# A change to a kernel

A Trainium2 kernel in raw Bass. Each change is traced through the code before it is run; then its result is given, and at the end why.

## The inputs

From the reference program:

~~~python
D_MODEL = 1024
BATCH = 1
SEQ = 512
DEPTH = 2
D_FF = 2816
N_SUB = 3
W_A = D_MODEL // 2
W_B = D_MODEL // 2
H_A = 8
DH_A = W_A // H_A
G_B = 8
DG_B = W_B // G_B
CONV_A = 4
CONV_B = 31
LRU_C = 8.0
W_C = D_MODEL
H_C = 8
DH_C = W_C // H_C
CHUNK = 128
EPS = 1e-6
_first_inputs = first_inputs
_narrow_inputs = first_inputs
GRID_W = 64
CTX_LEN = 256
N_EVEN = (DEPTH + 1) // 2
N_ODD = DEPTH // 2
RWKV_HEAD = 64
RWKV_HEADS = (3 * D_MODEL // 4) // RWKV_HEAD
RWKV_W = RWKV_HEADS * RWKV_HEAD
LORA_W = 64
LORA_A = 64
FOUR_GROUPS = 4
FOUR_W = D_MODEL - RWKV_W
FOUR_GROUP_W = FOUR_W // FOUR_GROUPS
MIX_W = RWKV_W + FOUR_W
N_SHIFT = 3 * RWKV_W + 2 * LORA_W + 2 * LORA_A
EVEN_IN = N_SHIFT + RWKV_W + 2 * FOUR_W
RWKV_GN_EPS = 64e-5
RET_HEADS = 8
RET_HEAD = D_MODEL // RET_HEADS
RET_W = RET_HEADS * RET_HEAD
ODD_IN = 4 * RET_W
RET_CHUNK = 128
ROPE_BASE = 10000.0
_drawn_inputs = setup_inputs
def setup_inputs(seed=0):
    out = dict(first_inputs(seed))
    for name, value in second_inputs(seed + 1).items():
        if name != "x":
            out[name + "_2"] = value
    return out
def setup_inputs(seed=0):
    import zlib
    import numpy as np
    out = dict(_drawn_inputs(seed))
    spreads = {}
    factors = {'ev_w2_2': 7.648,
     'ev_a2_2': 4.03,
     'ev_r_k_2': 3.781,
     'ev_lnx_g_2': 11.574,
     'ev_lnx_b_2': 28.88,
     'norm_post_2': 2.675}
    for name, (base, spread) in spreads.items():
        noise = np.random.default_rng([zlib.crc32(name.encode()), seed]).standard_normal(out[name].shape)
        drawn = base * np.exp(spread * noise) if base else spread * noise
        out[name] = __import__('jax').numpy.asarray(drawn.astype(out[name].dtype))
    for name, factor in factors.items():
        out[name] = (out[name] * factor).astype(out[name].dtype)
    return out
~~~

## The kernel

This version passes the check below. Parts that the changes do not touch are left out, as marked.

~~~python
from contextlib import ExitStack, contextmanager
import numpy as np
import concourse.bass as bass
from concourse import mybir
F32 = mybir.dt.float32
F32R = mybir.dt.float32r
ALU = mybir.AluOpType
ACT = mybir.ActivationFunctionType
AX = mybir.AxisListType
P = 128
D = 1024
DB = D // P
# ... lines 13 to 33 left out
class Names:
    def __init__(self, **values):
        self.values = values
    def __getattr__(self, name):
        return self.values[name]
# ... lines 39 to 70 left out
for _page, _rows in enumerate(PARAM_PAGES):
# ... lines 72 to 75 left out
    assert _r <= P
# ... lines 77 to 162 left out
def weights_sp(sp, K, index, ahead=True):
# ... lines 164 to 199 left out
def split_all(pool, K, phase, tiles, ahead=0):
# ... lines 201 to 210 left out
def multiply(pe, K, seg, i, s, j, tiles, outs, moving, first=True, last=True, before=None):
# ... lines 212 to 272 left out
def norm_pe(pe, N, K, banks, width, carried=False):
# ... lines 274 to 286 left out
def norm_dve(dve, N, K, banks, width, carried=False):
# ... lines 288 to 299 left out
def pre_act(act, K, S, mods, carried=False):
# ... lines 301 to 310 left out
def pre_dve(dve, K, S, mods, gain, banks, carried=False):
# ... lines 312 to 345 left out
def post_dve(dve, K, S, mods, gain, res, banks, after_pre=True, pre_count=None, before=None):
# ... lines 347 to 373 left out
def post_pool(pool, K, S, mods, after_pre=True):
# ... lines 375 to 446 left out
def quick_post_dve(dve, K, S, gate, gain, res, before=None):
# ... lines 448 to 517 left out
    ins.then_inc(S.y_ready, 1)
    act.wait_ge(S.post.ssq_done, 1)
    wide_roots_act(act, K, sums).then_inc(S.post.std_ready, 1)
def wide_post_pe(pe, K, S, sums):
    pe.wait_ge(S.post.ssq_added, DB - 1)
    wide_sums_pe(pe, K, sums, K.ssq, True, False)
    pe.wait_ge(S.post.sq_ready, DB)
    wide_sums_pe(pe, K, sums, K.sq[:, (DB - 1) % 2], False, True).then_inc(S.post.ssq_done, 1)
    pe.wait_ge(S.post.rstd_ready, 1)
    wide_spread_pe(pe, K).then_inc(S.post.spread, 1)
def wide_post_dve(dve, K, S, gates, gain, banks):
    for n, gate in enumerate(gates):
        dve.tensor_tensor(K.fac[:, n], gate, gain, ALU.mult).then_inc(S.fac_ready, 1)
    for b in range(DB - 1):
        squares_dve(dve, S.post, K, b, TOK)
    dve.wait_ge(S.post.std_ready, 1)
    dve.reciprocal(K.roots[0:96, :], K.roots[0:96, :]).then_inc(S.post.rstd_ready, 1)
    dve.wait_ge(S.fac_ready, 2)
    dve.wait_ge(S.y_ready, DB)
    dve.wait_ge(S.post.spread, 1)
    for b in range(DB):
        own, slot = b % 2, (b // 2) % 2
        if b >= 4:
            dve.wait_ge((S.x_even, S.x_odd)[own], b // 2 - 1)
            if own:
                dve.wait_ge(S.c_odd, b // 2 - 1)
        lat = banks[slot][:] if own else K.sq[:, slot, LAT]
        con = (K.ssq, K.var)[slot][:, 0:CTX] if own else K.sq[:, slot, CON]
        dve.scalar_tensor_tensor(lat, S.y[:, b, LAT], K.fac[:, 0, b:b + 1], K.spread[0][:], ALU.mult, ALU.mult)
        dve.scalar_tensor_tensor(con, S.y[:, b, CON], K.fac[:, 1, b:b + 1], K.spread[1][:, 0:CTX], ALU.mult,
                                 ALU.mult).then_inc(S.scaled, 1)
        if own:
            dve.wait_ge(S.scaled, b + 1)
            dve.tensor_tensor(K.x[:, b, :], K.x[:, b, :], lat, ALU.add).then_inc(S.x_odd, 1)
def wide_post_pool(pool, K, S):
    for b in range(DB):
        slot = (b // 2) % 2
        pool.wait_ge(S.scaled, b + 1)
        if b % 2:
            pool.tensor_tensor(K.xc[:, b, :], K.xc[:, b, :], (K.ssq, K.var)[slot][:, 0:CTX], ALU.add).then_inc(S.c_odd, 1)
        else:
            pool.tensor_tensor(K.x[:, b, :], K.x[:, b, :], K.sq[:, slot, LAT], ALU.add)
            pool.tensor_tensor(K.xc[:, b, :], K.xc[:, b, :], K.sq[:, slot, CON], ALU.add).then_inc(S.x_even, 1)
def wide_carry_act(act, K, S, sums):
    for b in range(DB):
        act.wait_ge((S.x_even, S.x_odd)[b % 2], b // 2 + 1)
        if b % 2:
            act.wait_ge(S.c_odd, b // 2 + 1)
        act.activation(S.y[:, b, LAT], K.x[:, b, :], ACT.Square)
        act.activation(S.y[:, b, CON], K.xc[:, b, :], ACT.Square).then_inc(S.carry.sq, 1)
    act.wait_ge(S.carry.sum, 1)
    wide_roots_act(act, K, sums).then_inc(S.carry.std, 1)
def wide_carry_pe(pe, K, S, sums):
    for b in range(DB):
        pe.wait_ge(S.carry.sq, b + 1)
        mm = wide_sums_pe(pe, K, sums, S.y[:, b], b == 0, b == DB - 1)
    mm.then_inc(S.carry.sum, 1)
    pe.wait_ge(S.carry.root, 1)
    wide_spread_pe(pe, K)
def wide_carry_dve(dve, K, S):
    dve.wait_ge(S.carry.std, 1)
    dve.reciprocal(K.roots[0:96, :], K.roots[0:96, :]).then_inc(S.carry.root, 1)
SUB_SEMS = ("scaled", "h_hi", "h_ready", "fac_ready", "y_ready", "x_even", "x_odd")
@contextmanager
def phase(K, *names, split=True):
    nc = K.nc
    with ExitStack() as ctx:
        S = Names()
        assert len(names) <= K.local_n, len(names)
        for k, name in enumerate(names):
            K.serial += 1
            h = ctx.enter_context(nc.semaphore(f"{name.replace('.', '_')}_{K.serial}", num=K.local0 + k))
            if "." in name:
                group, field = name.split(".")
                S.values.setdefault(group, Names()).values[field] = h
            else:
                S.values[name] = h
        S.sb = lambda name, shape, dt=F32: K.sbuf(ctx, name, shape, dt)
        S.psum = lambda name, shape, dt=F32: K.psum(ctx, name, shape, dt)
        if split:
# ... lines 598 to 604 stand in the diff
    for k in range(DB):
        for v, vec in enumerate(vecs):
            col = K.cact[:, vec, k:k + 1]
            out = acc[:, v, :] if k == DB - 1 else part[:, v, :]
            if k == 0:
                ins = dve.tensor_scalar(out, raw[:, k, :], col, None, ALU.mult)
            else:
                ins = dve.scalar_tensor_tensor(out, raw[:, k, :], col, part[:, v, :], ALU.mult, ALU.add)
            if v == len(vecs) - 1 and k == DB - 1:
                ins.then_inc(K.ada_used, 1)
            else:
                steps.start(ins)
        if k < DB - 1:
            steps.all()
def ada_pe(pe, K, m, nv, acc, cols):
    pe.wait_ge(K.ada_used, m + 1)
    for v in range(nv):
        for half in range(2):
            mm = pe.matmul(cols[:, 2 * v + half:2 * v + half + 1], acc[:, v, half * P:(half + 1) * P], K.ones[:, 0:1],
                           start=True, stop=True)
    mm.then_inc(K.ada_total, 1)
def ada_columns(dve, K, steps, m, bias, out, nv, cols):
    dve.wait_ge(K.ada_total, m + 1)
    for v in range(nv):
        steps.start(dve.tensor_tensor(out(v), cols[:, 2 * v:2 * v + 2], bias, ALU.add))
    steps.all()
def ada_ops(nv):
    return nv * DB - 1 + nv
def ada_chunk(dve, K, S, seg, i, s, base):
    steps, source, m = Steps(dve, S.steps, base), seg.ada, seg.ada_base + i
    n, slot = m - FIRST_ADA, (seg.ada_base + s - FIRST_ADA) % ADA
    dve.wait_ge(K.ada_landed[slot], (n - slot) * (16 // ADA) + 16)
    ada_sum(dve, K, steps, m, source.use, K.ada_raw[:, slot], S.ada_part, K.ada_acc)
    def finish():
        ada_columns(dve, K, steps, m, source.bias(i), source.out(i), source.vecs, S.ada_cols)
        assert steps.n == ada_ops(source.vecs)
    return finish
def start_phase(K):
    nc, A = K.nc, K.A
    u0 = K.weights.phases[0][0]
    with phase(K, "const_in", "x_in", "turned", "copied", "x_turned", "x_copied", "silu_ready", "steps",
               "spread", *CARRY_SEMS, *(f"first_landed{i}" for i in range(FIRST_ADA)), split=False) as S:
        S.rows_in = (K.pool_sem("rows_in0"), K.pool_sem("rows_in1"))
        xin = S.sb("x_in", [P, SEQ // P, D])
        first_raw = S.sb("first_ada", [P, FIRST_ADA, DB, ADA_W])
        first_landed = (S.first_landed0, S.first_landed1, S.first_landed2, S.first_landed3,
                        S.first_landed4, S.first_landed5, S.first_landed6, S.first_landed7)
        rows = S.sb("param_rows", [P, len(PARAM_PAGES), P])
        S.y = S.sb("squares", [P, DB, SEQ])
        pages = len(PARAM_PAGES)
        used = [sum(n for _, n in page) for page in PARAM_PAGES]
        first_rows = len(PARAM_PAGES[0]) + len(PARAM_PAGES[1])
        ps = [S.psum(f"turn{i}", [P, 512]) for i in range(4)]
        part = S.psum("ada_part", [P, 2, ADA_W])
        cols = [S.psum(f"ada_cols{i}", [P, 512]) for i in range(2)]
        col_of = lambda m: cols[m // (FIRST_ADA - 1)][:, 2 * m:2 * m + 2]
        acc = S.sb("first_sums", [P, FIRST_ADA, ADA_W])
        sums = K.sums
        with nc.Block() as block:
            @block.sync
            def _(sp):
                sp.dma_start(K.const[:], A["const"]).then_inc(S.const_in, 16)
                for m in range(FIRST_ADA):
                    sp.dma_start(first_raw[:, m], K.ada_src(0, m)).then_inc(first_landed[m], 16)
                load_ahead(sp, K, K.weights.phases[0])
            @block.scalar
            def _(act):
                act.dma_start(xin[:], A["x"].rearrange("a (t p) d -> p (a t) d", p=P)).then_inc(S.x_in, 16)
                act.wait_ge(S.copied, 2)
                for v, name in enumerate(("c", "c_2")):
                    act.activation(K.cact[:, v, :], K.pcol(name, DB), ACT.Silu).then_inc(S.silu_ready, 1)
                act.wait_ge(S.copied, pages)
                act.activation(K.cact[:, 2, :], K.pcol("c_ctx", DB), ACT.Silu).then_inc(S.silu_ready, 1)
                for b in range(DB):
                    act.wait_ge(S.x_turned, b + 1)
                    act.activation(K.x[:, b, :], ps[b % 4][:], ACT.Copy)
                    act.activation(S.y[:, b, :], ps[b % 4][:], ACT.Square).then_inc(S.x_copied, 1)
                act.wait_ge(S.carry.var, 1)
                act.activation(K.rstd[:, 0:SEQ // P], K.rstd[:, 0:SEQ // P], ACT.Sqrt).then_inc(S.carry.std, 1)
                split_hi(act, K, u0, 0, 0, 0, 8)
# ... lines 685 to 775 left out
def ffn_phase(K, index, layer, sub, which, carry=True):
# ... lines 777 to 790 left out
        K.sq = S.sb("sq", [P, 2, SEQ])
        K.ssq = S.sb("ssq", [P, SEQ])
# ... lines 793 to 926 left out
def out_pe(pe, K, S, seg, operand, banks_of, ready, done=0):
# ... lines 928 to 932 left out
def out_act(act, K, S, seg, banks_of, width, first_split, quick=None):
# ... lines 934 to 958 left out
        K.sq = S.sb("sq", [P, 2, SEQ])
        K.ssq = S.sb("ssq", [P, SEQ])
# ... lines 961 to 1289 left out
def mixer_c_phase(K, index, layer, sub):
    nc, A = K.nc, K.A
    values, gates, out_seg = K.weights.phases[index]
    in_seg = Names(n=2 * DB, per=1, base=values.base)
# ... lines 1294 to 1298 left out
        K.sq = S.sb("sq", [P, 2, SEQ])
        K.ssq = S.sb("ssq", [P, SEQ])
# ... lines 1301 to 1547 left out
        K.sq = K.rows[:, 0:2, :]
# ... lines 1549 to 2528 left out
        K.roots = S.sb("norm_roots", [P, THIRD])
# ... lines 2530 to 2711 left out
def odd_phase(K, index, layer):
# ... lines 2713 to 2724 left out
    with phase(K, *norm_names("pre"), *norm_names("post"), *SUB_SEMS, "tables", "logits", "decay_tables", "lg", "steps",
# ... lines 2726 to 2728 left out
        K.sq = S.sb("sq", [P, 2, TOK])
        K.ssq, K.var = S.sb("ssq", [P, SEQ]), S.sb("var", [P, SEQ])
# ... lines 2731 to 2766 left out
        with nc.Block() as block:
# ... lines 2768 to 3004 left out
            def _(dve):
# ... lines 3006 to 3057 left out
                assert steps.n == LRU_SCALE_STEPS
# ... lines 3059 to 3094 left out
        return self.w[:, :, at((i + self.first) * ADA_W, ADA_W)]
    def bias(self, i):
        return self.bias_cols[:, at((i + self.first) * 2, 2)]
    def out(self, i):
        return lambda v: self.out_cols(v)[:, at((i + self.first) * 2, 2)]
def second_block(K, ctx, first):
    with ExitStack() as even:
        K.xc = K.sbuf(ctx, "x_context", [P, DB, CTX])
        K.u = K.sbuf(even, "u", [P, SHIFT_BLOCKS, TOK])
        K.feat = K.sbuf(even, "dft_feat", [P, 2 * P])
        with ExitStack() as scan:
            K.rows = K.sbuf(scan, "q_r_rate", [P, 6, TOK])
            K.w_inv = K.sbuf(scan, "w_inv", [P, TOK])
            K.lora_w = K.sbuf(scan, "lora_w", [P, 2, P])
            K.carry = K.feat
            K.mixed = K.sbuf(scan, "mixed", [P, 2 * D])
            K.one_minus_ka = K.sbuf(scan, "one_minus_ka", [P, RB])
            K.w_last = [K.sbuf(scan, "w_last", [P, 2, TOK // CH]) for _ in range(3)]
            with ExitStack() as late:
                K.h = K.sbuf(late, "h", [P, 2, DB, TOK], F32R)
                K.w_hi = K.sbuf(late, "w_hi", [P, SPLIT, DB, P], F32R)
                K.w_lo = K.sbuf(late, "w_lo", [P, SPLIT, DB, P], F32R)
                K.late = K.sbuf(late, "late", [P, 2, TOK])
                even_in_phase(K, first, 0)
            even_scan_phase(K, first + 1)
        K.spread = [K.psum(ctx, f"factors{i}", [P, 512]) for i in range(2)]
        even_out_phase(K, first + 2, 0)
    odd_phase(K, first + 3, 1)
def build(nc, A, out):
    with ExitStack() as ctx:
        K = Names(nc=nc, A=A, out=out, serial=0)
        def sbuf(c, name, shape, dt=F32):
            K.serial += 1
            return c.enter_context(nc.sbuf_tensor(f"{name}_{K.serial}", shape, dt))
        def psum(c, name, shape, dt=F32):
            K.serial += 1
            return c.enter_context(nc.psum_tensor(f"{name}_{K.serial}", shape, dt))
        K.sbuf, K.psum = sbuf, psum
        sb = lambda name, shape, dt=F32: sbuf(ctx, name, shape, dt)
        sem = lambda name: ctx.enter_context(nc.semaphore(name))
        K.pool_sem = sem
        K.x = sb("x", [P, DB, SEQ])
        K.raw = sb("w_raw", [P, RAW, DB, P])
        K.params = sb("params", [P, len(PARAM_PAGES) * P])
        K.const = sb("const", [P, CONST_W])
        K.mods = sb("mods", [P, 144])
        K.mods2 = sb("mods2", [P, 2, 48])
        K.cact = sb("c_act", [P, 3, DB])
        K.fac = sb("fac", [P, 2, DB])
        K.fac2 = sb("fac2", [P, 2, DB])
        K.rstd = sb("norm_factors", [P, TOK // P])
        def const(name):
            c0, n = CONST_COLS[name]
            return K.const[:, c0:c0 + n]
        K.ident, K.ones, K.bd64 = const("ident"), const("ones"), const("bd64")
        K.shift4, K.shift2, K.pos, K.rpos = const("shift4"), const("shift2"), const("pos"), const("rpos")
        K.eps, K.half = const("eps"), const("half")
        def pcol(name, n):
            return K.params[:, PARAM_AT[name]:PARAM_AT[name] + n]
        K.pcol = pcol
        def mod_cols(layer, sub, kind):
            c0 = layer * 72 + (sub * 3 + kind) * DB
            return K.mods[:, c0:c0 + DB]
        K.mod_cols = mod_cols
        def mod2_cols(layer, v, kind):
            c0 = layer * 24 + kind * DB
            return K.mods2[:, v, c0:c0 + DB]
        K.mod2_cols = mod2_cols
        K.x_dram = nc.dram_tensor("x_wait", (P, DB, SEQ), F32, kind="Internal").ap()
        K.xc_dram = nc.dram_tensor("x_context_wait", (P, DB, CTX), F32, kind="Internal").ap()
        K.low_dram = nc.dram_tensor("low_wait", (2, TOK // CH, 2, 4 * (32 * CH + 32)), F32, kind="Internal").ap()
        K.inverse_dram = nc.dram_tensor("inverse_wait", (2, 2, TOK // CH, 2, CH * CH // 2), F32, kind="Internal").ap()
        K.late_dram = nc.dram_tensor("late_wait", (EVEN_BLOCKS - SHIFT_BLOCKS, P, TOK), F32, kind="Internal").ap()
        def norm_buffers(S, width):
            K.sq = S.sb("sq", [P, 2, width])
            K.ssq = S.sb("ssq", [P, width])
            K.var = S.sb("var", [P, width])
        K.norm_buffers = norm_buffers
        K.landed = [sem(f"landed{i}") for i in range(RAW)]
        K.hi_ready, K.lo_ready, K.chunks_done = sem("hi_ready"), sem("lo_ready"), sem("chunks_done")
# ... lines 3175 to 3183 stand in the diff
            rows128 = lambda ap: ap.rearrange("(r c) -> r c", c=P)
            one = {
                "a_conv_b": "a_conv_b", "b_conv_b": "b_conv_b", "b_norm_g": "b_norm_g", "b_norm_b": "b_norm_b",
                "a_lam": "a_lam", "c_b_in": "c_b_in", "c_norm_g": "c_norm_g", "c_norm_b": "c_norm_b",
                "c": "c", "c_2": "c_2", "k_k": "ev_k_k_2", "k_a": "ev_k_a_2", "mu": "ev_mu_2",
                "lnx_g": "ev_lnx_g_2", "lnx_b": "ev_lnx_b_2",
            }
            two = {"norm_pre_2": "norm_pre_2", "norm_post_2": "norm_post_2", "ada_b_2": "ada_b_2"}
            if name in ("ada_b0", "ada_b1"):
                return [(0, 72, rows128(A["ada_b"][int(name[-1])]))]
            if name in one:
                src = rows128(A[one[name]][0])
            elif name in two:
                src = A[two[name]].rearrange("l (r c) -> (l r) c", c=P)
            elif name in ("norm_pre", "norm_post"):
                src = A[name].rearrange("l s (r c) -> (l s r) c", c=P)
            elif name == "c_ctx":
                src = rows128(A["c_ctx_2"])
            elif name in ("a_conv_w", "b_conv_w"):
                src = A[name][0].rearrange("k (r c) -> (k r) c", c=P)
            elif name in ("w0", "a0"):
                src = A[f"ev_{name}_2"][0].rearrange("d (r c) -> (d r) c", c=P)
            elif name == "r_k":
                src = A["ev_r_k_2"][0].rearrange("(r t) c -> r (t c)", t=2)
            else:
                g = {"gate_br": 0, "gate_bi": 64}[name]
                src = A["a_gate_b"][0].rearrange("(b t) e -> b t e", t=2)[:, :, g:g + 64]
            return [(0, src.shape[0], src)]
        K.rows = rows
        K.row_loads = sum(len(page) for page in PARAM_PAGES)
        def ada1(layer, first):
            return AdaSource(A["ada_w"][layer], first, (0,), pcol(f"ada_b{layer}", 72),
                             lambda v: K.mods[:, 72 * layer:72 * layer + 72])
        def ada2(layer, first):
            return AdaSource(A["ada_w_2"][layer], first, (1, 2), pcol("ada_b_2", 48)[:, 24 * layer:24 * layer + 24],
                             lambda v: K.mods2[:, v, 24 * layer:24 * layer + 24])
        K.ada_src = lambda layer, m: ada1(layer, 0)(m)
        W = K.weights = Weights()
        def columns(w):
            w = w.rearrange("(k p) c -> p k c", p=P)
            return lambda j: w[:, :, at(j * P, P)]
        def ffn_weights(layer, which, parts, *down_ada):
            up = columns(A["ffn_w13"][layer, which])
            down = A["ffn_w2"][layer, which].rearrange("(k p) c -> p k c", p=P)
            segs, t0 = [], 0
            for turns, ada in parts:
                segs.append((turns, [lambda i, t0=t0: up(i + t0), lambda i, t0=t0: up(i + (t0 + FB))], ada))
                t0 += turns
            segs.append((DB, [lambda n, a=a, b=b: down[:, a:b, at(n * P, P)]
                              for a, b in ((0, 8), (8, 16), (16, FB))], *(down_ada or (None,))))
            return segs
        def proj(w, first, n):
            w = columns(w)
            return (n, [lambda i: w(i + first)], None)
        ab = columns(A["ab_w_in"][0])
        W.add(*ffn_weights(0, 0, [(22, ada1(0, 8))], ada1(0, 30), 6))
        W.add((2, [lambda i: ab(i + 8), lambda i: ab(i + 12)], None), proj(A["ab_w_in"][0], 4, 4),
              (1, [lambda i: ab(i + 11), lambda i: ab(i + 15)], None),
              (1, [lambda i: ab(i + 10), lambda i: ab(i + 14)], None),
              proj(A["ab_w_in"][0], 0, 4), proj(A["ab_w_out"][0], 0, DB))
        W.add(*ffn_weights(0, 1, [(22, ada1(1, 0))], ada1(1, 22), 7))
        W.add(*ffn_weights(1, 0, [(7, ada1(1, 29)), (12, ada2(0, 0)), (3, None)], ada2(1, 0), 6))
        W.add(proj(A["c_w_in"][0], DB, DB), proj(A["c_w_in"][0], 0, DB), proj(A["c_w_out"][0], 0, DB))
        W.add(*ffn_weights(1, 1, [(6, ada2(1, 6)), (16, None)]))
        first_even = len(W.phases)
        even = A["ev_w_in_2"][0]
        W.add(proj(even, 0, SHIFT_BLOCKS), proj(even, FOUR, 2), proj(even, GATE_R, 2), proj(even, GATE_F, 1))
        W.add(proj(even, GATE_R + 2, RB - 2), proj(even, GATE_F + 1, 1))
        W.add(proj(A["ev_w_out_2"][0], 0, DB))
        odd = columns(A["od_w_in_2"][0])
        W.add((1, [lambda i, j=j: odd(i + HEADS * j) for j in range(3)], None),
              (HEADS - 1, [*(lambda i, j=j: odd(i + (HEADS * j + 1)) for j in range(3)), lambda i: odd(i + HEADS * 3)], None),
              (1, [lambda i: odd(i + (HEADS * 4 - 1))], None), proj(A["od_w_out_2"][0], 0, DB))
        K.ada_raw = None
        with ExitStack() as first:
            K.ada_raw = sbuf(first, "ada_raw", [P, ADA, DB, ADA_W])
            K.ada_acc = sbuf(first, "ada_acc", [P, 2, ADA_W])
            K.root = sbuf(first, "norm_roots", [P, P])
            K.lam = sbuf(first, "lam", [P, 6, 4])
            K.sums = psum(first, "sums", [P, 512])
# ... lines 3264 to 3292 left out
~~~

## The check

Each version is built for the chip and then run in the instruction-level simulator with its race detector on. The run must end, and the outputs must be finite and agree with the reference within bounds. A version can fail by a data race, a semaphore race, a deadlock, NaN or inf, wrong values, a read of memory that it has not written, or a refusal by the build. The simulator fills memory that was never written with NaN and refuses most reads of bytes that still belong to an earlier tile.

## Change 1, to the kernel above

~~~diff
--- before.py
+++ after.py
@@ -598,7 +598,8 @@
             K.w_hi = S.sb("w_hi", [P, SPLIT, DB, P], F32R)
             K.w_lo = S.sb("w_lo", [P, SPLIT, DB, P], F32R)
         yield S
-    nc.all_engine_barrier(sems_to_clear=range(K.local0, K.local0 + K.local_n))
+    nc.gpsimd.sem_clear(range(K.local0, K.local0 + K.local_n))
+    K.values["local0"], K.values["other0"] = K.other0, K.local0
 def norm_names(group):
     return tuple(f"{group}.{n}" for n in NORM_SEMS)
 def ada_sum(dve, K, steps, m, vecs, raw, part, acc):
@@ -3175,9 +3176,9 @@
         K.ada_landed = [sem(f"ada_landed{i}") for i in range(ADA)]
         K.ada_used, K.ada_total = sem("ada_used"), sem("ada_total")
         K.local_n = 60
-        local = [nc.alloc_semaphore(name=f"local{i}") for i in range(K.local_n)]
-        K.local0 = local[0].num
-        assert [h.num for h in local] == list(range(K.local0, K.local0 + K.local_n))
+        local = [nc.alloc_semaphore(name=f"local{i}") for i in range(2 * K.local_n)]
+        K.local0, K.other0 = local[0].num, local[K.local_n].num
+        assert [h.num for h in local] == list(range(K.local0, K.local0 + 2 * K.local_n))
         for h in local:
             nc.release_semaphore(h)
         def rows(name):
~~~

### Trace

1. The diff, hunk by hunk.
 - Hunk 1, end of `phase`: `nc.all_engine_barrier(sems_to_clear=...)` becomes `nc.gpsimd.sem_clear(range(K.local0, K.local0 + K.local_n))`, followed by a store of swapped bases into `K.values["local0"]` and `K.values["other0"]`. It touches 60 semaphore numbers and two names of `K`.
 - Hunk 2, `build`: 120 numbers are reserved instead of 60, `K.other0` is set beside `K.local0`, and the assert covers 120 consecutive numbers. All are released again in `for h in local`.

2. Reservation. Does 120 exceed the chip? The Trainium skill gives 256 semaphores per NeuronCore. The printed persistent ones are `landed{i}`, `hi_ready`, `lo_ready`, `chunks_done`, `ada_landed{i}`, `ada_used`, `ada_total`, `rows_in0` and `rows_in1`. RAW and ADA are in lines left out, but `16 // ADA` keeps ADA at 16 or less. No printed line shows a shortage. The assert on consecutive numbers asks the same as before over a longer run. Nothing fails here on the printed lines.

3. Intended scheme. Phase 0 uses set A, gpsimd clears A, phase 1 uses set B while the clear runs, and A returns in phase 2. This needs `K.local0` to change between phases. In `phase`, each handle is made with `num=K.local0 + k`, so that read decides the set.

4. Does the swap reach that read? `class Names` has `self.values = values` and `def __getattr__(self, name): return self.values[name]`. Python calls `__getattr__` only when ordinary lookup fails. `build` executes `K.local0, K.other0 = local[0].num, local[K.local_n].num`, which puts both into the instance's own dictionary unless a `__setattr__` redirects it.

5. Could a `__setattr__` stand in the lines left out after the class? A simple one that stores into `self.values[name]` would be entered by `self.values = values` in `__init__`, where `values` does not yet exist, and `__getattr__` would then recurse on `values`. The printed `__init__` therefore fits a class with no such redirect. It also fits the printed style: dynamic names go through `S.values[name] = h`, fixed ones through `S.sb = ...`.

6. Hand run with local0 = a and other0 = a+60. After `build`: attributes local0 = a, other0 = a+60. End of `start_phase`: the right side reads (a+60, a), and `values["local0"] = a+60`, `values["other0"] = a` are written. The next `phase` reads `K.local0` and finds the attribute a, so the dictionary entry is never consulted. A middle phase such as `even_scan_phase` reads a again, and so does `odd_phase`. Every phase uses a to a+59; a+60 and above are never chosen here.

7. What now orders the clear against the next phase? Before, one all-engine barrier carried the clear. Now gpsimd alone issues the clear, and the next statement belongs to the next phase. The overview page of the Trainium skill says each engine has its own instruction stream and engines synchronize only through semaphores. Even if the end of `nc.Block()` joins the engines, that join comes before the clear; nothing follows it to hold sync, scalar, vector or tensor until the clear is done.

8. Values at the boundary. In `start_phase`, number a is `const_in`, left at 16, and a+1 is `x_in`, also 16; a+3 is `copied`, at least `pages`. The next phase names a, a+1 and a+3 afresh. If one of its waits runs before the clear, the old 16 satisfies it at once. If one of its increments lands before the clear, the clear erases it and a later wait starves. At the boundary after even_out, `odd_phase` puts `norm_names("pre")` first, on numbers even_out's semaphores have just used.

9. Other effects. If the end of a block does not join the engines, a phase's freed SBUF, such as `xin`, would also be reused while still read, and the clear would race with waits of its own phase. The printed lines do not show whether it joins, so this stays possible only. The `sem_clear` call is on gpsimd with a plain range, and no line marks it illegal.

10. Weighing. The unordered clear on reused numbers is present at every phase boundary on every schedule, since the swap never takes effect. A stale pass leading to a data race, or a lost increment leading to a hang, depends on timing. The forecast is that the race detector meets a clear not ordered with the next phase's waits and increments.

Verdict before the run: it fails with a semaphore race (chance of passing: 6 in 100).

### Result

The version failed with a semaphore race.

~~~text
SemaphoreRace: DVE (I-1867) increments semaphore 128:fac_ready_69 from 0 to 1 but is not ordered after Pool (I-446), which cleared it: on hardware the increment may land before that and be discarded.
~~~

## Trying a fix

Steps 4, 6 and 7 found this fault: `K.values["local0"]` never reaches `num=K.local0 + k`, so DVE's `fac_ready_69` takes number 128 from the set that Pool cleared. The repair must swap the attributes themselves, so that a phase lies between clear and reuse.

~~~diff
--- before.py
+++ after.py
@@ -600,5 +600,5 @@
         yield S
     nc.gpsimd.sem_clear(range(K.local0, K.local0 + K.local_n))
-    K.values["local0"], K.values["other0"] = K.other0, K.local0
+    K.local0, K.other0 = K.other0, K.local0
 def norm_names(group):
     return tuple(f"{group}.{n}" for n in NORM_SEMS)
~~~

Adjacent phases now use disjoint numbers. A set returns only after Pool has passed its clear and gone through another whole block. This holds if the end of a block joins the engines, which is likely, since the message names an increment after the clear and no event of the clear's own phase. The main risk is a block end that leaves an engine or freed memory unordered; a left-out use of `K.local0` is a smaller one. Chance of passing: 80 in 100.

The patched version passed the check.

The run passes with only the attribute swap changed, which confirms that the unused second set was the fault; the patched version was not run on a chip. The patch cures it and gives up no part of the change. That the end of a block joins the engines was a guess at lines not printed; the pass fits it but does not single it out. No printed line shows another place to mend.

## Why change 1 failed

The deciding rule is the message's own: an increment that is not ordered after a clear may be discarded. The Trainium skill's overview agrees that engines synchronize only through semaphores. In the original kernel `nc.all_engine_barrier(sems_to_clear=...)` ordered the clear for all engines. A chip could lose the increment and leave a wait on that semaphore starved; the changed version was not run on a chip, and the lines that use `fac_ready_69` cannot be told from the printed code.

The trace in hindsight. The forecast was right. Steps 4 and 6 decided it, and the message is the lost-increment case of step 8. Step 10 speaks of every phase boundary; the message reports one pair only, so the run does not show the other boundaries. Step 5 leaned on the printed `__init__` of the class; the failure of change 1 fits its reading that there is no redirect. Step 9's doubt whether the block's end joins the engines is not settled outright, though the patched version passed with no barrier added. Step 8's stale-wait case is not shown by the runs.

To carry over. When a change replaces a barrier by alternating between two semaphore sets, check that the swap writes the same name the allocation reads; with `__getattr__` classes, an instance attribute shadows the dictionary entry. Check too that something orders each clear before the next increments and waits on its set, on every engine that uses them.
